# A change to a kernel

A Trainium2 kernel in Tile. Each change is traced through the code before it is run; then its result is given, and at the end why.

## The reference

~~~python
import math
import jax, jax.numpy as jnp
from jax import lax
import numpy as np
D_MODEL = 2048
BATCH = 1
SEQ = 256
DEPTH = 1
N_MEM = 256
D_MIX = D_MODEL
D_CONV = 3 * D_MIX // 8
D_POOL = 3 * D_MIX // 8
D_XATT = D_MIX // 4
CONV_HEAD_DIM = 128
CONV_HEADS = D_CONV // CONV_HEAD_DIM
CONV_WIDTH = 3
POOL_WINDOWS = (2, 4, 8, 16)
POOL_GROUPS = len(POOL_WINDOWS)
POOL_GROUP_DIM = D_POOL // POOL_GROUPS
XATT_HEADS = 4
XATT_HEAD_DIM = D_XATT // XATT_HEADS
D_FF = ((8 * D_MODEL // 3 + 255) // 256) * 256
FFN_CONV_WIDTH = 3
D_IN = 3 * D_CONV + D_POOL + D_XATT
EPS = 1e-6
kernel_name = "hybrid_conv_pool_memxattn_block"
def rmsnorm(x, g):
    xf = x.astype(jnp.float32)
    y = xf * lax.rsqrt(jnp.mean(xf * xf, axis=-1, keepdims=True) + EPS)
    return (y * g.astype(jnp.float32)).astype(x.dtype)
def causal_dwconv(u, w):
    k = w.shape[0]
    s = u.shape[1]
    up = jnp.pad(u, ((0, 0), (k - 1, 0), (0, 0)))
    out = w[k - 1] * u
    for j in range(k - 1):
        out = out + w[j] * up[:, j:j + s]
    return out
def causal_pool_minus_self(v):
    s = v.shape[1]
    vf = v.astype(jnp.float32)
    c = jnp.pad(jnp.cumsum(vf, axis=1), ((0, 0), (1, 0), (0, 0), (0, 0)))
    t = jnp.arange(s, dtype=jnp.float32)[None, :, None]
    outs = []
    for g, k in enumerate(POOL_WINDOWS):
        cg = c[:, :, g]
        hi = cg[:, 1:]
        lo = jnp.pad(cg[:, :s + 1 - k], ((0, 0), (k - 1, 0), (0, 0)))
        cnt = jnp.minimum(t + 1.0, float(k))
        outs.append((hi - lo) / cnt - vf[:, :, g])
    return jnp.stack(outs, axis=2).astype(v.dtype)
def setup_inputs(seed: int = 0) -> dict:
    key = jax.random.key(seed)
    ks = jax.random.split(key, 18)
    f32 = jnp.float32
    nrm = lambda k, shape, scale: (jax.random.normal(k, shape, f32) * scale)
    gain = lambda k, shape: 1.0 + 0.05 * jax.random.normal(k, shape, f32)
    L = DEPTH
    return {
        "x": jax.random.normal(ks[0], (BATCH, SEQ, D_MODEL), f32),
        "mem": jax.random.normal(ks[1], (BATCH, N_MEM, D_MODEL), f32),
        "g_mix": gain(ks[2], (L, D_MODEL)),
        "g_mem": gain(ks[3], (L, D_MODEL)),
        "w_in": nrm(ks[4], (L, D_MODEL, D_IN), D_MODEL ** -0.5),
        "conv_w": nrm(ks[5], (L, CONV_WIDTH, D_CONV), CONV_WIDTH ** -0.5),
        "pool_w": nrm(ks[6], (L, POOL_GROUPS, POOL_GROUP_DIM, POOL_GROUP_DIM), POOL_GROUP_DIM ** -0.5),
        "pool_scale": gain(ks[7], (L, D_POOL)),
        "w_kv": nrm(ks[8], (L, D_MODEL, 2 * D_XATT), D_MODEL ** -0.5),
        "w_out": nrm(ks[9], (L, D_MIX, D_MODEL), D_MIX ** -0.5),
        "g_ffn": gain(ks[10], (L, D_MODEL)),
        "w_up": nrm(ks[11], (L, D_MODEL, 2 * D_FF), D_MODEL ** -0.5),
        "ffn_conv_w": nrm(ks[12], (L, FFN_CONV_WIDTH, 2 * D_FF), FFN_CONV_WIDTH ** -0.5),
        "ffn_conv_b": nrm(ks[13], (L, 2 * D_FF), 0.01),
        "w_down": nrm(ks[14], (L, D_FF, D_MODEL), D_FF ** -0.5),
        "g_final": gain(ks[15], (D_MODEL,)),
    }
def reference(x, mem, g_mix, g_mem, w_in, conv_w, pool_w, pool_scale, w_kv, w_out,
              g_ffn, w_up, ffn_conv_w, ffn_conv_b, w_down, g_final):
    b, s, _ = x.shape
    split_pts = [D_CONV, 2 * D_CONV, 3 * D_CONV, 3 * D_CONV + D_POOL]
    att_scale = 1.0 / math.sqrt(XATT_HEAD_DIM)
    for l in range(DEPTH):
        h = rmsnorm(x, g_mix[l])
        z = h @ w_in[l]
        cb, cc, cx, pv, q = jnp.split(z, split_pts, axis=-1)
        conv_out = cb * causal_dwconv(cc * cx, conv_w[l])
        pooled = causal_pool_minus_self(pv.reshape(b, s, POOL_GROUPS, POOL_GROUP_DIM))
        pool_out = jnp.einsum('bsgc,gcd->bsgd', pooled, pool_w[l]).reshape(b, s, D_POOL)
        pool_out = pool_out * pool_scale[l]
        m = rmsnorm(mem, g_mem[l])
        kv = m @ w_kv[l]
        k, v = jnp.split(kv, 2, axis=-1)
        k = k.reshape(b, N_MEM, XATT_HEADS, XATT_HEAD_DIM)
        v = v.reshape(b, N_MEM, XATT_HEADS, XATT_HEAD_DIM)
        qh = q.reshape(b, s, XATT_HEADS, XATT_HEAD_DIM)
        scores = jnp.einsum('bshd,bmhd->bhsm', qh, k).astype(jnp.float32) * att_scale
        probs = jax.nn.softmax(scores, axis=-1).astype(x.dtype)
        att = jnp.einsum('bhsm,bmhd->bshd', probs, v).reshape(b, s, D_XATT)
        mix = jnp.concatenate([conv_out, pool_out, att], axis=-1)
        x = x + mix @ w_out[l]
        h = rmsnorm(x, g_ffn[l])
        u = causal_dwconv(h @ w_up[l], ffn_conv_w[l]) + ffn_conv_b[l]
        gate, val = jnp.split(u, 2, axis=-1)
        x = x + (jax.nn.silu(gate) * val) @ w_down[l]
    return rmsnorm(x, g_final)
_drawn_inputs = setup_inputs
def setup_inputs(seed=0):
    import zlib
    import numpy as np
    out = dict(_drawn_inputs(seed))
    spreads = {}
    factors = {'g_mem': 8.0, 'ffn_conv_b': 22.53, 'pool_scale': 7.343, 'g_ffn': 4.476}
    for name, (base, spread) in spreads.items():
        noise = np.random.default_rng([zlib.crc32(name.encode()), seed]).standard_normal(out[name].shape)
        drawn = base * np.exp(spread * noise) if base else spread * noise
        out[name] = __import__('jax').numpy.asarray(drawn.astype(out[name].dtype))
    for name, factor in factors.items():
        out[name] = (out[name] * factor).astype(out[name].dtype)
    return out
~~~

## The kernel

This version passes the check below.

~~~python
import math
from contextlib import ExitStack
import concourse.bass as bass
import concourse.tile as tile
from concourse import mybir
from concourse._compat import with_exitstack
from concourse.masks import make_identity
F32 = mybir.dt.float32
F32R = mybir.dt.float32r
AF = mybir.ActivationFunctionType
ALU = mybir.AluOpType
AX = mybir.AxisListType
P = 128
EPS = 1e-6
WINDOWS = (2, 4, 8, 16)
@with_exitstack
def kernel_body(
    ctx: ExitStack,
    tc: tile.TileContext,
    x, mem, g_mix, g_mem, w_in, conv_w, pool_w, pool_scale, w_kv, w_out,
    g_ffn, w_up, ffn_conv_w, ffn_conv_b, w_down, g_final,
    out,
):
    nc = tc.nc
    S, D = x.shape[1], x.shape[2]
    KC = D // P
    TB = S // P
    NCONV = conv_w.shape[2] // P
    NPOOL = pool_scale.shape[1] // P
    NX = w_kv.shape[2] // 2 // P
    DFF = w_down.shape[1]
    NF = DFF // P
    assert S == 256 and mem.shape[1] == S and KC % 8 == 0 and NF % 2 == 0
    x, mem, out = x[0], mem[0], out[0]
    w_in, w_kv, w_out, w_up, w_down = w_in[0], w_kv[0], w_out[0], w_up[0], w_down[0]
    cpool = ctx.enter_context(tc.tile_pool(name="cpool", bufs=1))
    apool = ctx.enter_context(tc.tile_pool(name="apool", bufs=3))
    wpool = ctx.enter_context(tc.tile_pool(name="wpool", bufs=3))
    spool = ctx.enter_context(tc.tile_pool(name="spool", bufs=2))
    psum = ctx.enter_context(tc.tile_pool(name="psum", bufs=8, space=bass.MemoryType.PSUM))
    def bank(name):
        return psum.tile([P, 512], F32, tag="bank", name=name)
    ident = cpool.tile([P, P], F32, name="ident")
    make_identity(nc, ident)
    ones = cpool.tile([P, P], F32, name="ones")
    nc.gpsimd.memset(ones, 1.0)
    col = {}
    n_cols = 3 * KC + 3 * NCONV + NPOOL + 4 * 2 * NF
    cols = cpool.tile([P, n_cols], F32, name="cols")
    def columns(parts, at, queue):
        n = sum(v.shape[0] for _, v in parts)
        st = spool.tile([P, P], F32, tag="stage", name=f"stage_{at}")
        r = 0
        for name, v in parts:
            queue.dma_start(st[r : r + v.shape[0], :], v)
            col.setdefault(name, at + r)
            r += v.shape[0]
        pt = bank(f"pcol_{at}")
        nc.tensor.transpose(pt[:, :n], st[:n, :], ident[:n, :n])
        nc.vector.tensor_copy(cols[:, at : at + n], pt[:, :n])
        return at + n
    rows = lambda v: v.rearrange("(r c) -> r c", c=P)
    at = columns(
        [
            ("g_mem", rows(g_mem[0])),
            ("g_mix", rows(g_mix[0])),
            ("g_ffn", rows(g_ffn[0])),
            ("conv_w", conv_w[0].rearrange("j (r c) -> (j r) c", c=P)),
            ("pool_scale", rows(pool_scale[0])),
        ],
        0,
        nc.scalar,
    )
    def cvec(name, i):
        c = col[name] + i
        return cols[:, c : c + 1]
    def src_a(w, k0, nk, c0, ncol):
        return w[k0 * P : (k0 + nk) * P, c0 : c0 + ncol].rearrange("(k p) c -> p k c", p=P)
    stream = []
    loaded, split = {}, {}
    state = {"load": 0, "split": 0, "use": 0}
    LOAD_AHEAD, SPLIT_AHEAD = 3, 2
    def load(i):
        src, nk, ncol, pieces = stream[i]
        raw = wpool.tile([P, nk, ncol], F32, tag="raw", name=f"raw_{i}")
        step = nk // pieces
        for j in range(0, nk, step):
            nc.sync.dma_start(raw[:, j : j + step, :], src[:, j : j + step, :])
        loaded[i] = raw
    def split_tile(i):
        src, nk, ncol, pieces = stream[i]
        raw = loaded.pop(i)
        hi = wpool.tile([P, nk, ncol], F32R, tag="hi", name=f"hi_{i}")
        lo = wpool.tile([P, nk, ncol], F32R, tag="lo", name=f"lo_{i}")
        step = nk // pieces
        for j in range(0, nk, step):
            s = slice(j, j + step)
            nc.scalar.activation(hi[:, s, :], raw[:, s, :], AF.Copy)
            nc.vector.tensor_tensor(
                lo[:, s, :], raw[:, s, :], hi[:, s, :].bitcast(F32), op=ALU.subtract
            )
        split[i] = (hi, lo)
    def advance(n_load, n_split):
        while state["load"] < min(n_load, len(stream)):
            load(state["load"])
            state["load"] += 1
        while state["split"] < min(n_split, len(stream)):
            split_tile(state["split"])
            state["split"] += 1
    def next_tile():
        i = state["use"]
        state["use"] += 1
        advance(i + 1 + LOAD_AHEAD, i + 1 + SPLIT_AHEAD)
        return split.pop(i)
    UNITS = []
    n_units = NF // 2
    UNITS = [8, 7, n_units - 17, 2]
    D_UP = DFF
    def plan_a(w, c0, halves=(0, 1), pieces=1):
        for h in halves:
            stream.append((src_a(w, h * 8, 8, c0, 256), 8, 256, pieces))
    def plan_b(w, k0, nk, c0, ncol, per):
        for k in range(k0, k0 + nk, per):
            stream.append((src_a(w, k, per, c0, ncol), per, ncol, 1))
    COL_POOL = 3 * NCONV * P
    COL_Q = COL_POOL + NPOOL * P
    in_units = [COL_Q, COL_Q + 256]
    for j in range(0, NCONV, 2):
        in_units += [(NCONV + j) * P, (2 * NCONV + j) * P, j * P]
    in_units += [COL_POOL + j * P for j in range(0, NPOOL, 2)]
    plan_a(w_kv, 0, pieces=2)
    plan_a(w_kv, 256)
    plan_b(w_kv, 0, KC, NX * P, NX * P, 4)
    for c0 in in_units:
        plan_a(w_in, c0)
    for n2 in range(2):
        plan_b(w_out, 0, KC, n2 * 1024, 1024, 2)
    group_of = []
    u0 = 0
    for n in UNITS:
        group_of.append((u0, n))
        u0 += n
    sched = []
    for gi, (a, n) in enumerate(group_of):
        first = a if gi == 0 else a + 1
        for u in range(first, a + n):
            sched.append(("up", u, gi))
        if gi + 1 < len(group_of):
            sched.append(("up", a + n, gi + 1))
        sched.append(("down", gi, None))
    for what, a, b in sched:
        if what == "up" and a == 0:
            for h in (0, 1):
                plan_a(w_up, 0, (h,))
                plan_a(w_up, D_UP, (h,))
        elif what == "up":
            plan_a(w_up, a * 256)
            plan_a(w_up, D_UP + a * 256)
        else:
            a0, n = group_of[a]
            for n2 in range(2):
                plan_b(w_down, a0 * 2, n * 2, n2 * 1024, 1024, 2)
    def transpose_in(xt, actT, gname, ks, nm):
        for k in ks[::2]:
            pt = bank(f"pt_{nm}_{k}")
            for kk in range(2):
                for tb in range(TB):
                    o = kk * S + tb * P
                    nc.tensor.transpose(
                        pt[:, o : o + P], xt[:, tb, (k + kk) * P : (k + kk + 1) * P], ident
                    )
            for kk in range(2):
                g = cvec(gname, k + kk)
                s = pt[:, kk * S : (kk + 1) * S]
                nc.scalar.activation(actT[:, k + kk, :S], s, AF.Copy, scale=g)
                nc.vector.scalar_tensor_tensor(
                    actT[:, k + kk, S:], s, g, actT[:, k + kk, :S].bitcast(F32),
                    op0=ALU.mult, op1=ALU.subtract,
                )
    def rstd_of(ssq, nm):
        n = ssq.shape[1]
        v = spool.tile([P, n], F32, tag="nv", name=f"v_{nm}")
        r = spool.tile([P, n], F32, tag="nr", name=f"r_{nm}")
        t = spool.tile([P, n], F32, tag="nt", name=f"t_{nm}")
        nc.vector.tensor_scalar(v, ssq, 1.0 / D, EPS, op0=ALU.mult, op1=ALU.add)
        nc.scalar.activation(t, v, AF.Sqrt)
        nc.vector.reciprocal(r, t)
        nc.vector.tensor_tensor(t, r, r, op=ALU.mult)
        nc.vector.tensor_tensor(t, t, v, op=ALU.mult)
        nc.vector.tensor_scalar(t, t, -0.5, 1.5, op0=ALU.mult, op1=ALU.add)
        nc.vector.tensor_tensor(r, r, t, op=ALU.mult)
        return r
    def row_of(r, nm):
        dg = spool.tile([P, TB, P], F32, tag="w1k", name=f"dg_{nm}", bufs=6)
        pr = bank(f"prow_{nm}")
        for tb in range(TB):
            nc.vector.tensor_scalar(dg[:, tb, :], ident, r[:, tb : tb + 1], None, op0=ALU.mult)
            nc.tensor.matmul(
                pr[:, tb * P : (tb + 1) * P], ones, dg[:, tb, :], start=True, stop=True
            )
        row = cpool.tile([P, S], F32, name=f"row_{nm}")
        nc.vector.tensor_copy(row, pr[:, :S])
        return row
    def sumsq(xt, nm):
        ssq = spool.tile([P, TB], F32, tag="ssq", name=f"ssq_{nm}")
        for tb in range(TB):
            junk = wpool.tile([P, D], F32, tag="hi", name=f"junk_{nm}_{tb}")
            nc.scalar.activation(
                junk, xt[:, tb, :], AF.Square, accum_out=ssq[:, tb : tb + 1]
            )
        return ssq
    def mm_a(ps, wt, actT, k0, nk, first, last):
        hi, lo = wt
        for kk in range(nk):
            k = k0 + kk
            for mi in range(2):
                c = slice(mi * P, (mi + 1) * P)
                nc.tensor.matmul(
                    ps[mi], hi[:, kk, c], actT[:, k, :], start=first and kk == 0, stop=False
                )
                nc.tensor.matmul(
                    ps[mi][:, S:], lo[:, kk, c], actT[:, k, :S],
                    start=False, stop=last and kk == nk - 1,
                )
    def unit_a(actT, nm):
        ps = [bank(f"pa_{nm}_{mi}") for mi in range(2)]
        for h in range(2):
            mm_a(ps, next_tile(), actT, h * 8, 8, h == 0, h == 1)
        return ps
    def gather(ps, row, o):
        nc.scalar.activation(o, ps[:, S:], AF.Copy)
        nc.vector.tensor_tensor(o, ps[:, :S], o, op=ALU.add)
        nc.vector.tensor_tensor(o, o, row, op=ALU.mult)
    def mm_b(ps, wt, actT, ks, tbs, first, last):
        hi, lo = wt
        nk = len(ks)
        nn = hi.shape[2] // 512
        for kk, k in enumerate(ks):
            for tb in tbs:
                ah = actT[:, k, tb * P : (tb + 1) * P]
                al = actT[:, k, S + tb * P : S + (tb + 1) * P]
                f, l = first and kk == 0, last and kk == nk - 1
                for n in range(nn):
                    c = slice(n * 512, (n + 1) * 512)
                    nc.tensor.matmul(ps[tb][n], ah, hi[:, kk, c], start=f, stop=False)
                for n in range(nn):
                    c = slice(n * 512, (n + 1) * 512)
                    nc.tensor.matmul(ps[tb][n], ah, lo[:, kk, c], start=False, stop=False)
                for n in range(nn):
                    c = slice(n * 512, (n + 1) * 512)
                    nc.tensor.matmul(ps[tb][n], al, hi[:, kk, c], start=False, stop=l)
    memt = apool.tile([P, TB, D], F32, tag="act", name="memt")
    xt = cpool.tile([P, TB, D], F32, name="xt")
    mem_v = mem.rearrange("(t p) d -> p t d", p=P)
    x_v = x.rearrange("(t p) d -> p t d", p=P)
    q4 = D // 4
    nc.sync.dma_start(memt[:, :, :q4], mem_v[:, :, :q4])
    advance(1, 0)
    for c in range(1, 4):
        nc.sync.dma_start(memt[:, :, c * q4 : (c + 1) * q4], mem_v[:, :, c * q4 : (c + 1) * q4])
    advance(2, 1)
    mT = apool.tile([P, KC, 2 * S], F32R, tag="act", name="mT")
    transpose_in(memt, mT, "g_mem", range(0, 8), "mem")
    psk = [bank(f"pk_0_{mi}") for mi in range(2)]
    mm_a(psk, next_tile(), mT, 0, 8, True, False)
    transpose_in(memt, mT, "g_mem", range(8, 16), "mem")
    mm_a(psk, next_tile(), mT, 8, 8, False, True)
    ssq_m = sumsq(memt, "mem")
    r_m = rstd_of(ssq_m, "mem")
    nc.sync.dma_start(xt, x_v)
    psk2 = unit_a(mT, "k1")
    row_m = row_of(r_m, "mem")
    misc = apool.tile([P, 8192], F32, tag="act", name="misc")
    kT = misc[:, 0:1024].rearrange("p (h s) -> p h s", s=S)
    vv = misc[:, 1024:2048].rearrange("p (t d) -> p t d", d=NX * P)
    qT = misc[:, 2048:3072].rearrange("p (h s) -> p h s", s=S)
    rcnt = misc[:, 3072:4096].rearrange("p (g s) -> p g s", s=S)
    wp = misc[:, 4096 : 4096 + 2304].rearrange("p (t k c) -> p t k c", t=2, k=3)
    for i, ps in enumerate(psk + psk2):
        gather(ps, row_m, kT[:, i, :])
    psv = [[bank(f"pv_{tb}")] for tb in range(TB)]
    for i in range(KC // 4):
        mm_b(psv, next_tile(), mT, range(i * 4, i * 4 + 4), range(TB), i == 0, i == KC // 4 - 1)
    for tb in range(TB):
        nc.scalar.activation(vv[:, tb, :], psv[tb][0], AF.Copy, scale=r_m[:, tb : tb + 1])
    c_w = ffn_conv_w[0].rearrange("j (r c) -> (j r) c", c=P)
    c_b = rows(ffn_conv_b[0])
    nrow = c_w.shape[0]
    r = 0
    col["ffn_conv_w"] = at
    while r < nrow:
        n = min(P, nrow - r)
        at = columns([("ffn_conv_w", c_w[r : r + n])], at, nc.sync)
        r += n
    at = columns([("ffn_conv_b", c_b)], at, nc.sync)
    nc.gpsimd.memset(wp, 0.0)
    G = pool_w.shape[2]
    H = G - P
    for t in range(2):
        a, b = pool_w[0, 2 * t], pool_w[0, 2 * t + 1]
        nc.sync.dma_start(wp[:, t, 0, :G], a[:P])
        nc.sync.dma_start(wp[:H, t, 1, :G], a[P:])
        nc.sync.dma_start(wp[H:, t, 1, G:], b[:H])
        nc.sync.dma_start(wp[:, t, 2, G:], b[H:])
    cnt = spool.tile([P, S], F32, tag="w1k", name="cnt", bufs=6)
    nc.gpsimd.iota(cnt, [[1, S]], base=1, channel_multiplier=0, allow_small_or_imprecise_dtypes=True)
    for g, k in enumerate(WINDOWS):
        nc.vector.tensor_scalar(rcnt[:, g, :], cnt, float(k), None, op0=ALU.min)
    nc.vector.reciprocal(rcnt, rcnt)
    hT = apool.tile([P, KC, 2 * S], F32R, tag="act", name="hT")
    transpose_in(xt, hT, "g_mix", range(KC), "x")
    ssq_x = sumsq(xt, "x")
    r_x = rstd_of(ssq_x, "x")
    row_x = row_of(r_x, "x")
    mixT = apool.tile([P, KC, 2 * S], F32R, tag="act", name="mixT")
    def to_mix(c, src):
        nc.scalar.activation(mixT[:, c, :S], src, AF.Copy)
        nc.vector.tensor_tensor(
            mixT[:, c, S:], src, mixT[:, c, :S].bitcast(F32), op=ALU.subtract
        )
    scale = 1.0 / math.sqrt(P)
    att = {}
    def att_scores(h):
        ps = bank(f"psc_{h}")
        for b in range(TB):
            nc.tensor.matmul(
                ps[:, b * S : (b + 1) * S], qT[:, h, b * P : (b + 1) * P], kT[:, h, :],
                start=True, stop=True,
            )
        pv = ps.rearrange("p (b m) -> p b m", b=TB)
        mx = spool.tile([P, TB], F32, tag="mx", name=f"mx_{h}")
        nc.vector.tensor_reduce(mx, pv, axis=AX.X, op=ALU.max)
        nc.vector.tensor_scalar(mx, mx, -scale, None, op0=ALU.mult)
        pr = spool.tile([P, TB, S], F32, tag="w2k", name=f"probs_{h}")
        sm = spool.tile([P, TB], F32, tag="sm", name=f"sm_{h}")
        for b in range(TB):
            nc.scalar.activation(
                pr[:, b, :], pv[:, b, :], AF.Exp, bias=mx[:, b : b + 1], scale=scale,
                accum_out=sm[:, b : b + 1],
            )
        nc.vector.reciprocal(sm, sm)
        for b in range(TB):
            nc.vector.tensor_scalar(
                pr[:, b, :], pr[:, b, :], sm[:, b : b + 1], None, op0=ALU.mult
            )
        att[h] = pr
    def att_transpose(h):
        pr = att[h]
        pt = bank(f"ppt_{h}")
        for c in range(TB):
            for b in range(TB):
                o = c * S + b * P
                nc.tensor.transpose(pt[:, o : o + P], pr[:, b, c * P : (c + 1) * P], ident)
        pT = spool.tile([P, TB, S], F32, tag="w2k", name=f"probsT_{h}")
        nc.scalar.activation(pT.rearrange("p c s -> p (c s)"), pt, AF.Copy)
        att[h] = pT
    def att_values(h):
        pT = att.pop(h)
        ps = bank(f"pat_{h}")
        for c in range(TB):
            nc.tensor.matmul(
                ps[:, :S], vv[:, c, h * P : (h + 1) * P], pT[:, c, :],
                start=c == 0, stop=c == TB - 1,
            )
        o = spool.tile([P, S], F32, tag="w1k", name=f"atto_{h}", bufs=6)
        nc.scalar.activation(o, ps[:, :S], AF.Copy)
        to_mix(NCONV + NPOOL + h, o)
    steps = []
    for h in range(NX):
        for f in (att_scores, att_transpose, att_values):
            steps.append((f, h))
    def att_step():
        if steps:
            f, h = steps.pop(0)
            f(h)
    for i in range(2):
        ps = unit_a(hT, f"q{i}")
        for mi in range(2):
            gather(ps[mi], row_x, qT[:, 2 * i + mi, :])
    for j in range(0, NCONV, 2):
        ps_c = unit_a(hT, f"cc{j}")
        att_step()
        gt = []
        for mi in range(2):
            t = spool.tile([P, S], F32, tag="w1k", name=f"cc_{j + mi}", bufs=6)
            gather(ps_c[mi], row_x, t)
            gt.append(t)
        ps_x = unit_a(hT, f"cx{j}")
        att_step()
        cv = []
        for mi in range(2):
            u = spool.tile([P, S + 2], F32, tag="hpad", name=f"cu_{j + mi}", bufs=4)
            nc.gpsimd.memset(u[:, :2], 0.0)
            gather(ps_x[mi], row_x, u[:, 2:])
            nc.vector.tensor_tensor(u[:, 2:], u[:, 2:], gt[mi], op=ALU.mult)
            t = spool.tile([P, S], F32, tag="w1k", name=f"cv_{j + mi}", bufs=6)
            w = [cvec("conv_w", t_ * NCONV + j + mi) for t_ in range(3)]
            nc.scalar.activation(t, u[:, 2:], AF.Copy, scale=w[2])
            for s in (1, 0):
                nc.vector.scalar_tensor_tensor(
                    t, u[:, s : s + S], w[s], t, op0=ALU.mult, op1=ALU.add
                )
            cv.append(t)
        ps_b = unit_a(hT, f"cb{j}")
        att_step()
        for mi in range(2):
            t = spool.tile([P, S], F32, tag="w1k", name=f"cb_{j + mi}", bufs=6)
            gather(ps_b[mi], row_x, t)
            nc.vector.tensor_tensor(t, t, cv[mi], op=ALU.mult)
            to_mix(j + mi, t)
    PAD = 16
    pooled = []
    for j in range(0, NPOOL, 2):
        ps = unit_a(hT, f"pv{j}")
        att_step()
        for mi in range(2):
            i = j + mi
            v = spool.tile([P, PAD + S], F32, tag="hpad", name=f"pool_v{i}", bufs=4)
            nc.gpsimd.memset(v[:, :PAD], 0.0)
            gather(ps[mi], row_x, v[:, PAD:])
            c0, c1 = i * P, (i + 1) * P
            spans = []
            c = c0
            while c < c1:
                e = min(c1, (c // G + 1) * G)
                spans.append((c - c0, e - c0, c // G))
                c = e
            o = misc[:, 6400 + i * S : 6400 + (i + 1) * S]
            cur = v
            level = 0
            top = spans[-1][2]
            for g in range(top + 1):
                sh = 1 << g
                nxt = spool.tile([P, PAD + S], F32, tag="hpad", name=f"pool_s{i}_{g}", bufs=4)
                nc.gpsimd.tensor_copy(nxt[:, :PAD], v[:, :PAD])
                nc.gpsimd.tensor_tensor(
                    nxt[:, PAD:], cur[:, PAD:], cur[:, PAD - sh : PAD - sh + S], op=ALU.add
                )
                cur = nxt
                for a, b, gg in spans:
                    if gg == g:
                        nc.vector.tensor_tensor(
                            o[a:b], cur[a:b, PAD:], rcnt[a:b, g, :], op=ALU.mult
                        )
                        nc.vector.tensor_tensor(o[a:b], o[a:b], v[a:b, PAD:], op=ALU.subtract)
            pooled.append(o)
    while steps:
        att_step()
    advance(state["use"] + LOAD_AHEAD, state["use"] + SPLIT_AHEAD)
    for t in range(NPOOL // 3):
        for m in range(3):
            ks = [k for k in range(3) if abs(k - m) < 2]
            ps = bank(f"ppool_{t}_{m}")
            for k in ks:
                nc.tensor.matmul(
                    ps[:, :S], wp[:, t, k, m * P : (m + 1) * P], pooled[t * 3 + k],
                    start=k == ks[0], stop=k == ks[-1],
                )
            c = NCONV + t * 3 + m
            sc = cvec("pool_scale", t * 3 + m)
            nc.scalar.activation(mixT[:, c, :S], ps[:, :S], AF.Copy, scale=sc)
            nc.vector.scalar_tensor_tensor(
                mixT[:, c, S:], ps[:, :S], sc, mixT[:, c, :S].bitcast(F32),
                op0=ALU.mult, op1=ALU.subtract,
            )
    h2T = apool.tile([P, KC, 2 * S], F32R, tag="act", name="h2T")
    ssq4 = cpool.tile([P, TB, 4], F32, name="ssq4")
    def add_in(ps, n, tbs, nm, square=None):
        for nn in range(2):
            for tb in tbs:
                c = slice((n + nn) * 512, (n + nn + 1) * 512)
                nc.vector.tensor_tensor(xt[:, tb, c], ps[tb][nn], xt[:, tb, c], op=ALU.add)
                if square is not None:
                    junk = spool.tile([P, 512], F32, tag="w2k", name=f"jk_{nm}_{n + nn}_{tb}")
                    nc.scalar.activation(
                        junk, xt[:, tb, c], AF.Square,
                        accum_out=square[:, tb, n + nn : n + nn + 1],
                    )
    order = list(range(KC))
    for n2 in range(2):
        ps = [[bank(f"po_{n2}_{tb}_{n}") for n in range(2)] for tb in range(TB)]
        for i in range(KC // 2):
            mm_b(ps, next_tile(), mixT, order[2 * i : 2 * i + 2], range(TB), i == 0, i == KC // 2 - 1)
            if n2 == 1 and i == 1:
                transpose_in(xt, h2T, "g_ffn", range(0, 8), "x2")
        add_in(ps, n2 * 2, range(TB), f"o{n2}", ssq4)
    row_2 = None
    u_tiles = {}
    def up_matmul(u):
        if u:
            return [unit_a(h2T, f"g{u}"), unit_a(h2T, f"v{u}")]
        ps = [[bank(f"pu0_{w}_{mi}") for mi in range(2)] for w in range(2)]
        for h in range(2):
            if h == 1:
                transpose_in(xt, h2T, "g_ffn", range(8, 16), "x2")
            for w in range(2):
                mm_a(ps[w], next_tile(), h2T, h * 8, 8, h == 0, h == 1)
        return ps
    def up_finish(ps, u, w):
        outs = []
        for mi in range(2):
            m = w * NF + u * 2 + mi
            hp = spool.tile([P, S + 2], F32, tag="hpad", name=f"h_{u}_{w}_{mi}", bufs=4)
            nc.gpsimd.memset(hp[:, :2], 0.0)
            gather(ps[mi], row_2, hp[:, 2:])
            t = spool.tile([P, S], F32, tag="w1k", name=f"t_{u}_{w}_{mi}", bufs=6)
            cw = [cvec("ffn_conv_w", j * 2 * NF + m) for j in range(3)]
            nc.scalar.activation(
                t, hp[:, 2:], AF.Identity, bias=cvec("ffn_conv_b", m), scale=cw[2]
            )
            for s in (1, 0):
                nc.vector.scalar_tensor_tensor(
                    t, hp[:, s : s + S], cw[s], t, op0=ALU.mult, op1=ALU.add
                )
            if w == 0:
                nc.scalar.activation(t, t, AF.Silu)
            outs.append(t)
        return outs
    def up(u, gi):
        nonlocal row_2
        if gi not in u_tiles:
            u_tiles[gi] = apool.tile([P, 16, 2 * S], F32R, tag="act", name=f"u_{gi}")
        ut = u_tiles[gi]
        base = group_of[gi][0]
        if u == 0:
            ps_g, ps_v = up_matmul(0)
            ssq2 = spool.tile([P, TB], F32, tag="ssq", name="ssq_2")
            nc.vector.tensor_reduce(ssq2, ssq4, axis=AX.X, op=ALU.add)
            row_2 = row_of(rstd_of(ssq2, "x2"), "x2")
            gates = up_finish(ps_g, u, 0)
        else:
            ps_g = unit_a(h2T, f"g{u}")
            gates = up_finish(ps_g, u, 0)
            ps_v = unit_a(h2T, f"v{u}")
        vals = up_finish(ps_v, u, 1)
        for mi in range(2):
            c = (u - base) * 2 + mi
            nc.vector.tensor_tensor(gates[mi], gates[mi], vals[mi], op=ALU.mult)
            nc.scalar.activation(ut[:, c, :S], gates[mi], AF.Copy)
            nc.vector.tensor_tensor(
                ut[:, c, S:], gates[mi], ut[:, c, :S].bitcast(F32), op=ALU.subtract
            )
    gfin = None
    for what, a, b in sched:
        if what == "up":
            up(a, b)
            continue
        gi = a
        ut = u_tiles[gi]
        nk = group_of[gi][1] * 2
        last_group = gi == len(group_of) - 1
        for n2 in range(2):
            ps = [[bank(f"pd_{gi}_{n2}_{tb}_{n}") for n in range(2)] for tb in range(TB)]
            if not last_group:
                for i in range(nk // 2):
                    mm_b(ps, next_tile(), ut, (2 * i, 2 * i + 1), range(TB), i == 0, i == nk // 2 - 1)
                add_in(ps, n2 * 2, range(TB), f"d{gi}")
            else:
                tiles = [next_tile() for _ in range(nk // 2)]
                for tb in range(TB):
                    for i, wt in enumerate(tiles):
                        mm_b(ps, wt, ut, (2 * i, 2 * i + 1), (tb,), i == 0, i == nk // 2 - 1)
                    add_in(ps, n2 * 2, (tb,), f"d{gi}", ssq4)
                    if n2 == 1:
                        if gfin is None:
                            gfin = wpool.tile([P, D], F32, tag="raw", name="gfin")
                            nc.sync.dma_start(gfin, g_final[None, :].to_broadcast([P, D]))
                        s1 = spool.tile([P, 1], F32, tag="s1", name=f"s1_{tb}")
                        nc.vector.tensor_reduce(s1, ssq4[:, tb, :], axis=AX.X, op=ALU.add)
                        rf = rstd_of(s1, f"f{tb}")
                        for c in range(2):
                            cs = slice(c * 1024, (c + 1) * 1024)
                            nc.vector.scalar_tensor_tensor(
                                xt[:, tb, cs], xt[:, tb, cs], rf[:, 0:1], gfin[:, cs],
                                op0=ALU.mult, op1=ALU.mult,
                            )
                            nc.sync.dma_start(out[tb * P : (tb + 1) * P, cs], xt[:, tb, cs])
_INS = [
    "x", "mem", "g_mix", "g_mem", "w_in", "conv_w", "pool_w", "pool_scale", "w_kv", "w_out",
    "g_ffn", "w_up", "ffn_conv_w", "ffn_conv_b", "w_down", "g_final",
]
_OUTS = [((1, 256, 2048), "float32")]
def kernel(**inputs):
    import numpy as _np
    import concourse.bacc as _bacc
    import concourse.tile as _tile
    from concourse import mybir as _mybir
    from concourse.bass_utils import run_bass_kernel_spmd as _run
    nc = _bacc.Bacc("TRN2", target_bir_lowering=False, num_devices=1)
    arrays, args = {}, []
    for name in _INS:
        a = _np.ascontiguousarray(inputs[name])
        arrays[f"in_{name}_dram"] = a
        args.append(nc.dram_tensor(f"in_{name}_dram", a.shape, _mybir.dt.from_np(a.dtype), kind="ExternalInput").ap())
    for i, (shape, dtype) in enumerate(_OUTS):
        dt = _mybir.dt.from_np(_np.dtype(dtype))
        args.append(nc.dram_tensor(f"out_{i}_dram", shape, dt, kind="ExternalOutput").ap())
    with _tile.TileContext(nc) as tc:
        kernel_body(tc, *args)
    r = _run(nc, [arrays], core_ids=[0])
    got = tuple(r.results[0][f"out_{i}_dram"] for i in range(len(_OUTS)))
    return got[0]
~~~

## The check

Each version is built for the chip and then run in the instruction-level simulator with its race detector on. The run must end, and the outputs must be finite and agree with the reference within bounds. A version can fail by a data race, a semaphore race, a deadlock, NaN or inf, wrong values, a read of memory that it has not written, or a refusal by the build. The simulator fills memory that was never written with NaN and refuses most reads of bytes that still belong to an earlier tile. Tile gives a tile its slot at its first write; tiles of one tag take their slots in the order in which the code first writes them, while other ready work may be reordered; a deadlock over slots is found when the kernel is built.

## Change 1, to the kernel above

~~~diff
--- before.py
+++ after.py
@@ -60,17 +60,7 @@
         nc.vector.tensor_copy(cols[:, at : at + n], pt[:, :n])
         return at + n
     rows = lambda v: v.rearrange("(r c) -> r c", c=P)
-    at = columns(
-        [
-            ("g_mem", rows(g_mem[0])),
-            ("g_mix", rows(g_mix[0])),
-            ("g_ffn", rows(g_ffn[0])),
-            ("conv_w", conv_w[0].rearrange("j (r c) -> (j r) c", c=P)),
-            ("pool_scale", rows(pool_scale[0])),
-        ],
-        0,
-        nc.scalar,
-    )
+    at = columns([("g_mem", rows(g_mem[0]))], 0, nc.scalar)
     def cvec(name, i):
         c = col[name] + i
         return cols[:, c : c + 1]
@@ -80,11 +70,13 @@
     loaded, split = {}, {}
     state = {"load": 0, "split": 0, "use": 0}
     LOAD_AHEAD, SPLIT_AHEAD = 3, 2
-    def load(i):
+    def load(i, between=None):
         src, nk, ncol, pieces = stream[i]
         raw = wpool.tile([P, nk, ncol], F32, tag="raw", name=f"raw_{i}")
         step = nk // pieces
         for j in range(0, nk, step):
+            if between is not None:
+                between(j // step)
             nc.sync.dma_start(raw[:, j : j + step, :], src[:, j : j + step, :])
         loaded[i] = raw
     def split_tile(i):
@@ -125,16 +117,18 @@
     COL_POOL = 3 * NCONV * P
     COL_Q = COL_POOL + NPOOL * P
     in_units = [COL_Q, COL_Q + 256]
+    in_units += [COL_POOL + j * P for j in range(0, NPOOL, 2)]
     for j in range(0, NCONV, 2):
         in_units += [(NCONV + j) * P, (2 * NCONV + j) * P, j * P]
-    in_units += [COL_POOL + j * P for j in range(0, NPOOL, 2)]
-    plan_a(w_kv, 0, pieces=2)
-    plan_a(w_kv, 256)
+    for k in range(0, KC, 4):
+        stream.append((src_a(w_kv, k, 4, 0, NX * P), 4, NX * P, 2))
     plan_b(w_kv, 0, KC, NX * P, NX * P, 4)
     for c0 in in_units:
         plan_a(w_in, c0)
+    out_order = list(range(NCONV, KC)) + list(range(NCONV))
     for n2 in range(2):
-        plan_b(w_out, 0, KC, n2 * 1024, 1024, 2)
+        for k in out_order[::2]:
+            plan_b(w_out, k, 2, n2 * 1024, 1024, 2)
     group_of = []
     u0 = 0
     for n in UNITS:
@@ -213,7 +207,7 @@
         hi, lo = wt
         for kk in range(nk):
             k = k0 + kk
-            for mi in range(2):
+            for mi in range(len(ps)):
                 c = slice(mi * P, (mi + 1) * P)
                 nc.tensor.matmul(
                     ps[mi], hi[:, kk, c], actT[:, k, :], start=first and kk == 0, stop=False
@@ -231,68 +225,84 @@
         nc.scalar.activation(o, ps[:, S:], AF.Copy)
         nc.vector.tensor_tensor(o, ps[:, :S], o, op=ALU.add)
         nc.vector.tensor_tensor(o, o, row, op=ALU.mult)
-    def mm_b(ps, wt, actT, ks, tbs, first, last):
+    def mm_b(ps, wt, actT, ks, tbs, first, last, ns=None):
         hi, lo = wt
         nk = len(ks)
-        nn = hi.shape[2] // 512
+        ns = range(hi.shape[2] // 512) if ns is None else ns
         for kk, k in enumerate(ks):
             for tb in tbs:
                 ah = actT[:, k, tb * P : (tb + 1) * P]
                 al = actT[:, k, S + tb * P : S + (tb + 1) * P]
                 f, l = first and kk == 0, last and kk == nk - 1
-                for n in range(nn):
+                for n in ns:
                     c = slice(n * 512, (n + 1) * 512)
                     nc.tensor.matmul(ps[tb][n], ah, hi[:, kk, c], start=f, stop=False)
-                for n in range(nn):
+                for n in ns:
                     c = slice(n * 512, (n + 1) * 512)
                     nc.tensor.matmul(ps[tb][n], ah, lo[:, kk, c], start=False, stop=False)
-                for n in range(nn):
+                for n in ns:
                     c = slice(n * 512, (n + 1) * 512)
                     nc.tensor.matmul(ps[tb][n], al, hi[:, kk, c], start=False, stop=l)
     memt = apool.tile([P, TB, D], F32, tag="act", name="memt")
     xt = cpool.tile([P, TB, D], F32, name="xt")
     mem_v = mem.rearrange("(t p) d -> p t d", p=P)
     x_v = x.rearrange("(t p) d -> p t d", p=P)
-    q4 = D // 4
-    nc.sync.dma_start(memt[:, :, :q4], mem_v[:, :, :q4])
-    advance(1, 0)
-    for c in range(1, 4):
-        nc.sync.dma_start(memt[:, :, c * q4 : (c + 1) * q4], mem_v[:, :, c * q4 : (c + 1) * q4])
-    advance(2, 1)
+    for i in range(KC // 4):
+        def mem_piece(j, i=i):
+            c = slice((i * 2 + j) * 2 * P, (i * 2 + j + 1) * 2 * P)
+            nc.sync.dma_start(memt[:, :, c], mem_v[:, :, c])
+        if i < LOAD_AHEAD:
+            load(i, mem_piece)
+            state["load"] = i + 1
+        else:
+            mem_piece(0)
+            mem_piece(1)
     mT = apool.tile([P, KC, 2 * S], F32R, tag="act", name="mT")
-    transpose_in(memt, mT, "g_mem", range(0, 8), "mem")
-    psk = [bank(f"pk_0_{mi}") for mi in range(2)]
-    mm_a(psk, next_tile(), mT, 0, 8, True, False)
-    transpose_in(memt, mT, "g_mem", range(8, 16), "mem")
-    mm_a(psk, next_tile(), mT, 8, 8, False, True)
-    ssq_m = sumsq(memt, "mem")
-    r_m = rstd_of(ssq_m, "mem")
-    nc.sync.dma_start(xt, x_v)
-    psk2 = unit_a(mT, "k1")
-    row_m = row_of(r_m, "mem")
+    psk = [bank(f"pk_{mi}") for mi in range(NX)]
+    transpose_in(memt, mT, "g_mem", range(0, 2), "mem")
+    advance(0, 1)
+    for i in range(KC // 4):
+        wt = next_tile()
+        for j in range(2):
+            k = i * 4 + j * 2
+            if k:
+                transpose_in(memt, mT, "g_mem", range(k, k + 2), "mem")
+            hi, lo = wt
+            jj = slice(j * 2, j * 2 + 2)
+            mm_a(psk, (hi[:, jj, :], lo[:, jj, :]), mT, k, 2, k == 0, k == KC - 2)
+    at = columns(
+        [
+            ("g_mix", rows(g_mix[0])),
+            ("g_ffn", rows(g_ffn[0])),
+            ("conv_w", conv_w[0].rearrange("j (r c) -> (j r) c", c=P)),
+            ("pool_scale", rows(pool_scale[0])),
+        ],
+        at,
+        nc.sync,
+    )
+    for c in range(4):
+        cs = slice(c * D // 4, (c + 1) * D // 4)
+        nc.sync.dma_start(xt[:, :, cs], x_v[:, :, cs])
+    r_m = rstd_of(sumsq(memt, "mem"), "mem")
     misc = apool.tile([P, 8192], F32, tag="act", name="misc")
     kT = misc[:, 0:1024].rearrange("p (h s) -> p h s", s=S)
     vv = misc[:, 1024:2048].rearrange("p (t d) -> p t d", d=NX * P)
     qT = misc[:, 2048:3072].rearrange("p (h s) -> p h s", s=S)
     rcnt = misc[:, 3072:4096].rearrange("p (g s) -> p g s", s=S)
     wp = misc[:, 4096 : 4096 + 2304].rearrange("p (t k c) -> p t k c", t=2, k=3)
-    for i, ps in enumerate(psk + psk2):
-        gather(ps, row_m, kT[:, i, :])
     psv = [[bank(f"pv_{tb}")] for tb in range(TB)]
+    hT = apool.tile([P, KC, 2 * S], F32R, tag="act", name="hT")
     for i in range(KC // 4):
         mm_b(psv, next_tile(), mT, range(i * 4, i * 4 + 4), range(TB), i == 0, i == KC // 4 - 1)
+        if i == 0:
+            row_m = row_of(r_m, "mem")
+            for h in range(NX):
+                gather(psk[h], row_m, kT[:, h, :])
+        transpose_in(xt, hT, "g_mix", range(i * 4, i * 4 + 4), "x")
     for tb in range(TB):
         nc.scalar.activation(vv[:, tb, :], psv[tb][0], AF.Copy, scale=r_m[:, tb : tb + 1])
-    c_w = ffn_conv_w[0].rearrange("j (r c) -> (j r) c", c=P)
-    c_b = rows(ffn_conv_b[0])
-    nrow = c_w.shape[0]
-    r = 0
-    col["ffn_conv_w"] = at
-    while r < nrow:
-        n = min(P, nrow - r)
-        at = columns([("ffn_conv_w", c_w[r : r + n])], at, nc.sync)
-        r += n
-    at = columns([("ffn_conv_b", c_b)], at, nc.sync)
+    r_x = rstd_of(sumsq(xt, "x"), "x")
+    mixT = apool.tile([P, KC, 2 * S], F32R, tag="act", name="mixT")
     nc.gpsimd.memset(wp, 0.0)
     G = pool_w.shape[2]
     H = G - P
@@ -305,14 +315,10 @@
     cnt = spool.tile([P, S], F32, tag="w1k", name="cnt", bufs=6)
     nc.gpsimd.iota(cnt, [[1, S]], base=1, channel_multiplier=0, allow_small_or_imprecise_dtypes=True)
     for g, k in enumerate(WINDOWS):
-        nc.vector.tensor_scalar(rcnt[:, g, :], cnt, float(k), None, op0=ALU.min)
-    nc.vector.reciprocal(rcnt, rcnt)
-    hT = apool.tile([P, KC, 2 * S], F32R, tag="act", name="hT")
-    transpose_in(xt, hT, "g_mix", range(KC), "x")
-    ssq_x = sumsq(xt, "x")
-    r_x = rstd_of(ssq_x, "x")
-    row_x = row_of(r_x, "x")
-    mixT = apool.tile([P, KC, 2 * S], F32R, tag="act", name="mixT")
+        nc.gpsimd.memset(rcnt[:, g, :], 1.0 / k)
+    nc.vector.reciprocal(cnt[:, : WINDOWS[-1]], cnt[:, : WINDOWS[-1]])
+    for g, k in enumerate(WINDOWS):
+        nc.vector.tensor_copy(rcnt[:, g, :k], cnt[:, :k])
     def to_mix(c, src):
         nc.scalar.activation(mixT[:, c, :S], src, AF.Copy)
         nc.vector.tensor_tensor(
@@ -375,39 +381,10 @@
             f(h)
     for i in range(2):
         ps = unit_a(hT, f"q{i}")
+        if i == 0:
+            row_x = row_of(r_x, "x")
         for mi in range(2):
             gather(ps[mi], row_x, qT[:, 2 * i + mi, :])
-    for j in range(0, NCONV, 2):
-        ps_c = unit_a(hT, f"cc{j}")
-        att_step()
-        gt = []
-        for mi in range(2):
-            t = spool.tile([P, S], F32, tag="w1k", name=f"cc_{j + mi}", bufs=6)
-            gather(ps_c[mi], row_x, t)
-            gt.append(t)
-        ps_x = unit_a(hT, f"cx{j}")
-        att_step()
-        cv = []
-        for mi in range(2):
-            u = spool.tile([P, S + 2], F32, tag="hpad", name=f"cu_{j + mi}", bufs=4)
-            nc.gpsimd.memset(u[:, :2], 0.0)
-            gather(ps_x[mi], row_x, u[:, 2:])
-            nc.vector.tensor_tensor(u[:, 2:], u[:, 2:], gt[mi], op=ALU.mult)
-            t = spool.tile([P, S], F32, tag="w1k", name=f"cv_{j + mi}", bufs=6)
-            w = [cvec("conv_w", t_ * NCONV + j + mi) for t_ in range(3)]
-            nc.scalar.activation(t, u[:, 2:], AF.Copy, scale=w[2])
-            for s in (1, 0):
-                nc.vector.scalar_tensor_tensor(
-                    t, u[:, s : s + S], w[s], t, op0=ALU.mult, op1=ALU.add
-                )
-            cv.append(t)
-        ps_b = unit_a(hT, f"cb{j}")
-        att_step()
-        for mi in range(2):
-            t = spool.tile([P, S], F32, tag="w1k", name=f"cb_{j + mi}", bufs=6)
-            gather(ps_b[mi], row_x, t)
-            nc.vector.tensor_tensor(t, t, cv[mi], op=ALU.mult)
-            to_mix(j + mi, t)
     PAD = 16
     pooled = []
     for j in range(0, NPOOL, 2):
@@ -444,10 +421,7 @@
                         )
                         nc.vector.tensor_tensor(o[a:b], o[a:b], v[a:b, PAD:], op=ALU.subtract)
             pooled.append(o)
-    while steps:
-        att_step()
-    advance(state["use"] + LOAD_AHEAD, state["use"] + SPLIT_AHEAD)
-    for t in range(NPOOL // 3):
+    def pool_out(t):
         for m in range(3):
             ks = [k for k in range(3) if abs(k - m) < 2]
             ps = bank(f"ppool_{t}_{m}")
@@ -463,6 +437,52 @@
                 mixT[:, c, S:], ps[:, :S], sc, mixT[:, c, :S].bitcast(F32),
                 op0=ALU.mult, op1=ALU.subtract,
             )
+    for j in range(0, NCONV, 2):
+        ps_c = unit_a(hT, f"cc{j}")
+        if j == 0:
+            pool_out(0)
+            pool_out(1)
+        att_step()
+        gt = []
+        for mi in range(2):
+            t = spool.tile([P, S], F32, tag="w1k", name=f"cc_{j + mi}", bufs=6)
+            gather(ps_c[mi], row_x, t)
+            gt.append(t)
+        ps_x = unit_a(hT, f"cx{j}")
+        att_step()
+        cv = []
+        for mi in range(2):
+            u = spool.tile([P, S + 2], F32, tag="hpad", name=f"cu_{j + mi}", bufs=4)
+            nc.gpsimd.memset(u[:, :2], 0.0)
+            gather(ps_x[mi], row_x, u[:, 2:])
+            nc.vector.tensor_tensor(u[:, 2:], u[:, 2:], gt[mi], op=ALU.mult)
+            t = spool.tile([P, S], F32, tag="w1k", name=f"cv_{j + mi}", bufs=6)
+            w = [cvec("conv_w", t_ * NCONV + j + mi) for t_ in range(3)]
+            nc.scalar.activation(t, u[:, 2:], AF.Copy, scale=w[2])
+            for s in (1, 0):
+                nc.vector.scalar_tensor_tensor(
+                    t, u[:, s : s + S], w[s], t, op0=ALU.mult, op1=ALU.add
+                )
+            cv.append(t)
+        ps_b = unit_a(hT, f"cb{j}")
+        att_step()
+        for mi in range(2):
+            t = spool.tile([P, S], F32, tag="w1k", name=f"cb_{j + mi}", bufs=6)
+            gather(ps_b[mi], row_x, t)
+            nc.vector.tensor_tensor(t, t, cv[mi], op=ALU.mult)
+            to_mix(j + mi, t)
+    while steps:
+        att_step()
+    c_w = ffn_conv_w[0].rearrange("j (r c) -> (j r) c", c=P)
+    c_b = rows(ffn_conv_b[0])
+    nrow = c_w.shape[0]
+    r = 0
+    col["ffn_conv_w"] = at
+    while r < nrow:
+        n = min(P, nrow - r)
+        at = columns([("ffn_conv_w", c_w[r : r + n])], at, nc.sync)
+        r += n
+    at = columns([("ffn_conv_b", c_b)], at, nc.sync)
     h2T = apool.tile([P, KC, 2 * S], F32R, tag="act", name="h2T")
     ssq4 = cpool.tile([P, TB, 4], F32, name="ssq4")
     def add_in(ps, n, tbs, nm, square=None):
@@ -476,13 +496,12 @@
                         junk, xt[:, tb, c], AF.Square,
                         accum_out=square[:, tb, n + nn : n + nn + 1],
                     )
-    order = list(range(KC))
     for n2 in range(2):
         ps = [[bank(f"po_{n2}_{tb}_{n}") for n in range(2)] for tb in range(TB)]
         for i in range(KC // 2):
-            mm_b(ps, next_tile(), mixT, order[2 * i : 2 * i + 2], range(TB), i == 0, i == KC // 2 - 1)
-            if n2 == 1 and i == 1:
-                transpose_in(xt, h2T, "g_ffn", range(0, 8), "x2")
+            mm_b(ps, next_tile(), mixT, out_order[2 * i : 2 * i + 2], range(TB), i == 0, i == KC // 2 - 1)
+            if n2 == 1 and i in (2, 3):
+                transpose_in(xt, h2T, "g_ffn", range((i - 2) * 4, (i - 1) * 4), "x2")
         add_in(ps, n2 * 2, range(TB), f"o{n2}", ssq4)
     row_2 = None
     u_tiles = {}
@@ -491,10 +510,10 @@
             return [unit_a(h2T, f"g{u}"), unit_a(h2T, f"v{u}")]
         ps = [[bank(f"pu0_{w}_{mi}") for mi in range(2)] for w in range(2)]
         for h in range(2):
-            if h == 1:
-                transpose_in(xt, h2T, "g_ffn", range(8, 16), "x2")
             for w in range(2):
                 mm_a(ps[w], next_tile(), h2T, h * 8, 8, h == 0, h == 1)
+                if h == 0 and w == 0:
+                    transpose_in(xt, h2T, "g_ffn", range(8, 16), "x2")
         return ps
     def up_finish(ps, u, w):
         outs = []
~~~

### Trace

1. The hunks, in the diff's order.
   - `columns` first carries only `g_mem`. The other small vectors move after the K matmuls, on `nc.sync`.
   - `load` gains a `between` callback.
   - Stream order changes: K weights become four tiles `[P,4,512]`, pool units precede conv units, and w_out rows follow `out_order`.
   - `mm_a` loops over `len(ps)`, and `mm_b` takes `ns`.
   - mem and weight loads interleave, with K accumulating in four banks. The x load comes in four pieces, and `hT` is built inside the V loop.
   - `rcnt` is built from memsets plus a 16-wide reciprocal.
   - `row_x` moves after the first q unit, `pool_out` becomes a function called in the first conv pass, and the FFN columns move after conv.
   - The `x2` transposes move. One `advance` call goes.

2. Columns. `g_mem` takes 0..15. The second call adds 16+16+18+6 = 56 rows, within the 128-row stage, so `at` = 72. FFN adds 264+88, ending at 424 = `n_cols`. The first `cvec` on `g_mix` is in the V loop, after the second call. `conv_w` and `pool_scale` are read later still, and the FFN columns are read in `up_finish`, after their new position. Every name is set in `col` before use.

3. Does each `next_tile` meet the tile it expects? K takes tiles 0..3 and V takes 4..7. Next come q0 and q1, three pool units, then cc, cx, cb three times, in the order of `in_units`. For w_out, `out_order` is 6..15,0..5. `plan_b(w_out, k, 2, ...)` with k = 6,8,10,12,14,0,2,4 loads rows k and k+1, and use i passes `out_order[2*i : 2*i + 2]`: [6,7] first, [14,15] at i = 4, [4,5] last. Weights and activation chunks agree.

4. Initial loads. `pieces` = 2 and `nk` = 4 give step 2, so `between` gets 0 and 1. The mem columns are `(i*2+j)*256` onward: 0..255 first, 1792..2047 last, covering all 2048. Raw tiles 0..2 fill three slots. `advance(0, 1)` splits tile 0, and use 0 then loads raw_3 into a slot whose reader was already written. Use i loads through i+3 and splits through i+2, so each new raw slot waits on an earlier split. No cycle there.

5. The hi and lo slots, with `junk` in tag `hi`. During use 3 the tiles 3, 4 and 5 are held. When `sumsq(memt)` comes, tile 3's matmuls precede it in the code, so `junk_mem_0` can take that slot, and it is free again for the second junk. Should the second instead need tile 4's slot, that tile's V matmuls in `mm_b` do not depend on `r_m`: `row_of(r_m, "mem")` follows `mm_b` at i = 0. The same holds at `sumsq(xt)`, after tile 7. Dropping the `advance` call delays nothing: the last `next_tile` had already called `advance` with the same counts.

6. K accumulation. `psk` has four banks of 512 fp32. For k = 0, kk = 0, each `ps[mi]` gets a start matmul over all 512 columns, then `lo` adds into columns 256..511. Could the interleaved start flags clear one another? The Trainium skill's PSUM page says a first matmul clears bits across its own 2 KiB bank; the four groups and the `pt_mem_*` transposes are in separate bank tiles. The middle trip i = 2, j = 0 has k = 8, views `hi[:, 0:2, :]`, and no start. The last, k = 14, kk = 1, carries stop. `mT[:, k]` is written by `transpose_in(... range(k, k + 2) ...)` just before.

7. Bank count. `pk_0..3` live until the gathers. Beside them come `pcol_16`, `pv_0`, `pv_1` and `prow_mem`: eight at most, and `pcol_16` is released by a copy waiting only on its DMA. The `pt_x_*` tiles follow the gathers in code order. `prow_mem` needs `r_m`, which needs `memt` and a hi slot, both available per step 5. No bank wait points back to a later instruction.

8. Tag `act`, three slots. First writes run memt, mT, misc (through the kT gather at i = 0), hT, mixT. hT needs one slot: memt is last read by `sumsq`, earlier in the code. mixT is first written by `att_values(0)` in the third pool pass; the V matmuls on mT are over. h2T needs one slot, hT's or misc's: the readers of hT (q, pool and conv units) and of misc (pool passes, attention, `pool_out`) all precede out-projection. u_0 then needs one more, and the other of the two is free. The chain closes.

9. `rcnt`. The memset gives 1/k everywhere. `cnt` is 1..256 and its first 16 entries are inverted, then `rcnt[:, g, :k]` receives 1/(t+1) for t < k. For k = 4: 1, 1/2, 1/3, 1/4, then 1/4. This equals the reciprocal of min(t+1, k). The operands are SBUF, legal on both engines; columns 3072..4095 do not meet `wp` at 4096.

10. Moved pool work. `pool_out(0)` and `pool_out(1)` follow all six `pooled.append(o)` calls and fill mixT chunks 6..11. `ps_c` keeps two banks while each `ppool` bank is drained. Attention has 12 steps over 3 pool and 9 conv passes, so scores, transpose and values fall in the same phase per pass. Tag `w1k` sees cc pair, cv pair, one atto, cb pair; cc is already consumed when cb is written. `row_x` exists before the first q gather.

11. Out-projection and u = 0. At n2 = 1, i = 2 and 3 transpose chunks 0..3 and 4..7 of `xt`, columns 0..1023, finished by `add_in` at n2 = 0. Four `po_1` banks plus pt banks fit. Chunks 8..15 come after the first gate half and before any h = 1 matmul; both w at h = 0 read only 0..7. The weight order gate, value, gate, value matches the plan.

12. Residual weighing. No new tile sizes appear: K tiles are 4*512*4 = 8 KiB, as before. The riskiest new access is junk in tag `hi` while four K banks are held. The position of `row_of` after `mm_b` at i = 0, with tile 3 already consumed, closes it. No fault was found, so the forecast is a pass.

Verdict before the run: it passes the check (chance of passing: 88 in 100).

### Result

The version passed the check.

## Why change 1 passed

A near version gave wrong values:

~~~text
output 0 (1, 256, 2048): relative error 1.402e+00 (under 2e-2 is asked for); farthest at (0, 125, 1727): -4.356806755065918 for 2.852199077606201
~~~

From that version to this one:

~~~diff
--- before.py
+++ after.py
@@ -126,6 +126,8 @@
     for c0 in in_units:
         plan_a(w_in, c0)
+    out_order = list(range(NCONV, KC)) + list(range(NCONV))
     for n2 in range(2):
-        plan_b(w_out, 0, KC, n2 * 1024, 1024, 2)
+        for k in out_order[::2]:
+            plan_b(w_out, k, 2, n2 * 1024, 1024, 2)
     group_of = []
     u0 = 0
@@ -495,9 +497,8 @@
                         accum_out=square[:, tb, n + nn : n + nn + 1],
                     )
-    order = list(range(NCONV, KC)) + list(range(NCONV))
     for n2 in range(2):
         ps = [[bank(f"po_{n2}_{tb}_{n}") for n in range(2)] for tb in range(TB)]
         for i in range(KC // 2):
-            mm_b(ps, next_tile(), mixT, order[2 * i : 2 * i + 2], range(TB), i == 0, i == KC // 2 - 1)
+            mm_b(ps, next_tile(), mixT, out_order[2 * i : 2 * i + 2], range(TB), i == 0, i == KC // 2 - 1)
             if n2 == 1 and i in (2, 3):
                 transpose_in(xt, h2T, "g_ffn", range((i - 2) * 4, (i - 1) * 4), "x2")
~~~

The change could most easily have broken at the out-projection. It makes pool and attention chunks of `mixT` come first, so the order in which w_out rows are queued must follow the order in which chunks are consumed. `next_tile()` hands tiles out purely by position in `stream`; nothing ties a tile to a chunk. That rule comes from the code.

Here one list serves both sides. `for k in out_order[::2]` with `plan_b(w_out, k, 2, n2 * 1024, 1024, 2)` queues rows 6, 8, 10, 12, 14, 0, 2, 4 with their successors, and `out_order[2 * i : 2 * i + 2]` consumes [6, 7] first and [4, 5] last.

The near version kept `plan_b(w_out, 0, KC, n2 * 1024, 1024, 2)`, which queues rows 0, 2, ..., 14, while its `order` began at `NCONV`. Chunks 6 and 7 then met weight rows 0 and 1, and all eight tiles of each half were mismatched. Shapes, starts, stops and waits stayed legal, so only finite wrong numbers came out: relative error 1.402e+00. The message gives no chunk, but the two versions differ only in these lines.

In the kernel before the change, `order = list(range(KC))` matched the natural queue order.

The trace in hindsight. The forecast was right. Step 3 decided it: it wrote out both the queued and the consumed w_out orders and matched them at the first, fifth and last use. Recounted: 72 columns before the FFN vectors and 424 in all, eight banks, 12 attention steps. Step 12 named `junk` in tag `hi` as the riskiest access, while the near run shows the weight order was a live one. The build and run settle the slot and bank doubts of steps 4, 5, 7 and 8 for this checker; a chip was not run.

To carry over. When a change reorders a contraction whose weights arrive through a positional queue, write out the queued row order and the consumed chunk order for first, middle and last use, and check that one list drives both.
